# A change to a kernel

A Trainium2 kernel in raw Bass. Each change is traced through the code before it is run; then its result is given, and at the end why.

## The inputs

From the reference program:

~~~python
D_MODEL = 1024
BATCH = 1
SEQ = 1024
DEPTH = 2
N_MEM = 256
D_MAIN = D_MODEL
N_POOL_GROUPS = 4
POOL_WINDOWS = (2, 4, 8, 16)
POOL_GROUP = D_MAIN // N_POOL_GROUPS
FOX_HEADS = 16
FOX_HEAD_DIM = D_MAIN // FOX_HEADS
MEM_HEADS = 4
MEM_HEAD_DIM = 128
D_MEM = MEM_HEADS * MEM_HEAD_DIM
D_MIX = D_MAIN + D_MEM
D_IN = 2 * D_MIX
N_A = DEPTH // 2
N_B = DEPTH - N_A
Q_BLOCK = 128
ALPHA = (2 * DEPTH) ** 0.25
BETA = (8 * DEPTH) ** -0.25
LN_EPS = 1e-5
DEPTH_2 = 1
MIX_WIDTH = D_MODEL
GMLP_WIDTH = MIX_WIDTH // 2
RWKV_WIDTH = MIX_WIDTH - GMLP_WIDTH
HEAD_DIM = 64
GMLP_HEADS = GMLP_WIDTH // HEAD_DIM
RWKV_HEADS = RWKV_WIDTH // HEAD_DIM
CHUNK = 128
DECAY_LORA = 32
ICLR_LORA = 32
GATE_LORA = 96
RWKV_PROJ = 3 * RWKV_WIDTH + DECAY_LORA + ICLR_LORA + GATE_LORA
IN_WIDTH = 2 * GMLP_WIDTH + RWKV_PROJ
N_GROUPS = 4
EXPERTS_PER_GROUP = 8
N_EXPERTS = N_GROUPS * EXPERTS_PER_GROUP
TOP_K = 2
EXPERT_HIDDEN = 512
MOE_BLOCK = 128
RMS_EPS = 1e-6
GN_EPS = 64e-5
def setup_inputs(seed=0):
    out = dict(first_inputs(seed))
    for name, value in second_inputs(seed + 1).items():
        if name != "x":
            out[name + "_2"] = value
    return out
def setup_inputs(seed=0):
    import zlib
    import numpy as np
    out = dict(_drawn_inputs(seed))
    spreads = {}
    factors = {'mem': 2.888,
     'w_mem_kv': 2.747,
     'pool_scale': 3.359,
     'ada_b_2': 4.137,
     'norm1_g_2': 3.245,
     'gmlp_ln_w_2': 8.0,
     'gmlp_ln_b_2': 8.0,
     'gmlp_bs_2': 3.234,
     'rwkv_w2_2': 8.0,
     'rwkv_k_k_2': 21.809,
     'rwkv_k_a_2': 4.827,
     'rwkv_gn_w_2': 8.0,
     'rwkv_gn_b_2': 39.903,
     'norm2_g_2': 3.248,
     'router_group_b_2': 8.0,
     'router_expert_b_2': 25.15}
    for name, (base, spread) in spreads.items():
        noise = np.random.default_rng([zlib.crc32(name.encode()), seed]).standard_normal(out[name].shape)
        drawn = base * np.exp(spread * noise) if base else spread * noise
        out[name] = __import__('jax').numpy.asarray(drawn.astype(out[name].dtype))
    for name, factor in factors.items():
        out[name] = (out[name] * factor).astype(out[name].dtype)
    return out
~~~

## The kernel

This version passes the check below. Parts that the changes do not touch are left out, as marked.

~~~python
import math
from contextlib import ExitStack
import concourse.bass as bass
from concourse import mybir
F32 = mybir.dt.float32
F32R = mybir.dt.float32r
BF16 = mybir.dt.bfloat16
I32 = mybir.dt.int32
U32 = mybir.dt.uint32
ALU = mybir.AluOpType
ACT = mybir.ActivationFunctionType
X = mybir.AxisListType.X
P = 128
D = 1024
S = 1024
NT = S // P
ND = D // P
HALF = 512
NH = S // HALF
# ... lines 20 to 26 left out
MEM_HEADS = 4
MEM_SCALE = 128.0 ** -0.5
NY = ND + MEM_HEADS
GATE0 = NY
POOL_WINDOWS = (2, 4, 8, 16)
# ... lines 32 to 37 left out
        self.banks, self.full, self.free = banks, full, free
# ... lines 39 to 42 left out
        before = self.n - len(self.banks)
        return self.banks[self.at[key] % len(self.banks)], (before if before > 0 else None)
    def next(self):
        before = self.n + 1 - len(self.banks)
        return self.banks[self.n % len(self.banks)], (before if before > 0 else None)
    def nth(self, key):
        return self.at[key] + 1
# ... lines 50 to 53 left out
        self.sem, self.n = sem, 0
# ... lines 55 to 60 left out
        self.nc, self.ctx = nc, ctx
        self.of_stage = None
    def sem(self, name):
        if self.of_stage is None:
            return self.ctx.enter_context(self.nc.semaphore(name))
        self.of_stage.append(self.nc.alloc_semaphore(name=name))
        return self.of_stage[-1]
# ... lines 68 to 73 left out
    def sb(self, name, shape, dt=F32, ctx=None, **options):
        return (ctx or self.ctx).enter_context(self.nc.sbuf_tensor(name, shape, dt, **options))
# ... lines 76 to 78 left out
def keep_warm(nc, E, pe, ring, n):
    bank, free = ring.next()
    wait(pe, ring.free, free)
    for _ in range(n):
        nc.tensor.matmul(bank[:, 0:P], E.ident[:], E.ident[:], start=True, stop=True)
class SplitX:
    def __init__(self, nc, E, name):
        self.nc, self.E = nc, E
        self.hi_set = E.sem(name + "_x_hi_set")
    def round(self, act):
        for d in range(ND):
            self.nc.scalar.copy(self.E.x_hi[:, d, :], self.E.xT[:, d, :]).then_inc(self.hi_set, 1)
    def rest(self, dve):
        E = self.E
        for d in range(ND):
            dve.wait_ge(self.hi_set, d + 1)
            self.nc.vector.tensor_tensor(E.x_lo[:, d, :], E.xT[:, d, :], E.x_hi[:, d, :].bitcast(F32), ALU.subtract)
class SplitProducts:
    def __init__(self, nc, E, name, st, used):
        self.nc, self.E, self.used = nc, E, used
        self.slots = [E.sb(f"{name}_{i}", [P, ND, P], ctx=st) for i in range(2)]
# ... lines 100 to 122 stand in the diff
            last = self.nc.tensor.matmul(bank[:], lo[:, d, :], E.x_hi[:, d, cols], start=False, stop=(d == ND - 1))
        return last
def stage_constants(nc, E, A):
    with ExitStack() as st:
# ... lines 127 to 132 left out
        turned = Ring(E.banks[0:4], E.sem("turn_full"), E.sem("turn_free"))
        turned2 = Ring(E.banks[4:8], E.sem("turn2_full"), E.sem("turn2_free"))
# ... lines 135 to 138 left out
        with nc.Block() as block:
            @block.sync
            def _(sp):
                sp.dma_start(mem_rows[:], A["mem"].rearrange("o (m p) d -> p (o m) d", p=P)).then_inc(mem_landed, 16)
                xv = A["x"].rearrange("o (t p) d -> p (o t) d", p=P)
                sp.dma_start(x_rows[:, 0:4, :], xv[:, 0:4, :]).then_inc(x_landed, 16)
                sp.dma_start(x_rows[:, 4:8, :], xv[:, 4:8, :]).then_inc(x_landed2, 16)
                sp.dma_start(E.pool_scale[:], A["pool_scale_cols"]).then_inc(small_landed, 16)
                sp.dma_start(E.b_forget[:], A["b_forget"].rearrange("(h o) -> h o", o=1)).then_inc(small_landed, 16)
# ... lines 148 to 153 stand in the diff
                nc.gpsimd.memset(E.ident[:], 0.0).then_inc(id_set, 1)
                nc.gpsimd.memset(E.causal[:], 0.0).then_inc(id_set, 1)
                pool.wait_ge(id_set, 2)
                nc.gpsimd.affine_select(out=E.ident[:], in_=E.ident[:], compare_op=ALU.not_equal, fill=1.0, base=0,
                                        pattern=[[-1, P]], channel_multiplier=1).then_inc(id_set, 1)
                nc.gpsimd.affine_select(out=E.causal[:], in_=E.causal[:], compare_op=ALU.is_ge, fill=MASKED, base=0,
                                        pattern=[[-1, P]], channel_multiplier=1).then_inc(id_set, 1)
                for g, w in enumerate(POOL_WINDOWS):
                    nc.gpsimd.iota(E.icount[:, g, :], pattern=[[1, PAD]], base=1, channel_multiplier=0,
                                   allow_small_or_imprecise_dtypes=True).then_inc(const_set, 1)
# ... lines 164 to 189 left out
            def _(act):
                evacuate(act, nc.scalar.copy, turned, 0)
            @block.vector
            def _(dve):
                link = Chain(E.dve_chain)
                link.n = E.chain_n
                dve.wait_ge(const_set, len(POOL_WINDOWS))
                for g, w in enumerate(POOL_WINDOWS):
                    link(dve, nc.vector.tensor_scalar(E.icount[:, g, :], E.icount[:, g, :], float(w), None, ALU.min))
                link(dve, nc.vector.reciprocal(E.icount[:], E.icount[:]))
                link(dve, nc.vector.memset(E.ones[:], 1.0))
                link(dve, nc.vector.memset(E.eps_ln[:], LN_EPS))
                link(dve, nc.vector.memset(E.eps_rms[:], RMS_EPS))
                link(dve, nc.vector.memset(E.eps_gn[:], GN_EPS))
                evacuate(dve, nc.vector.tensor_copy, turned2, 1)
                E.chain_n = link.n
def stage_memory_kv(nc, E, A):
    with ExitStack() as st:
        halves, landed = E.kv_w, E.kv_landed
        ring = Ring(E.banks, E.sem("mkv_full"), E.sem("mkv_free"))
        split = SplitX(nc, E, "kv")
        with nc.Block() as block:
            @block.tensor
            def _(pe):
                pe.wait_ge(landed[0], 16)
# ... lines 215 to 220 left out
                pe.wait_ge(landed[1], 16)
# ... lines 222 to 228 left out
            def _(act):
                split.round(act)
                for h in range(MEM_HEADS):
                    act.wait_ge(ring.full, ring.nth(("k", h)))
                    nc.scalar.copy(E.mkT[:, h, :], ring.bank(("k", h))[:, 0:N_MEM])
# ... lines 234 to 239 stand in the diff
class MemoryAttention:
    def __init__(self, nc, E, layer, ringA, ringD, st):
        self.nc, self.E, self.ringA, self.ringD = nc, E, ringA, ringD
# ... lines 243 to 275 left out
        for hf in range(NH):
# ... lines 277 to 302 left out
        for hf in range(NH):
# ... lines 304 to 325 left out
def stage_layer0(nc, E, A):
    with ExitStack() as st:
# ... lines 328 to 334 left out
        ringA = Ring(E.banks[0:4], E.sem("l0A_full"), E.sem("l0A_free"))
        ringD = Ring(E.banks[4:8], E.sem("l0D_full"), E.sem("l0D_free"))
        pm_set = E.sem("pm_set")
        attn = MemoryAttention(nc, E, 0, ringA, ringD, st)
        win = A["w_in"][0].rearrange("(c p) n -> p c n", p=P)
        G = len(POOL_WINDOWS)
# ... lines 341 to 346 left out
        def used(eng, n):
            kind, c, _ = order[n]
            ring = ringD if kind in "uq" else ringA
            eng.wait_ge(ring.full, ring.nth((kind, n // 6, c, NH - 1)))
        split = SplitProducts(nc, E, "w0", st, used)
# ... lines 352 to 363 left out
        with nc.Block() as block:
            @block.tensor
            def _(pe):
                def project(g):
                    for kind, c, col in order[6 * g:6 * g + 6]:
                        n = 6 * g + (("u", "u", "g", "g", "q", "m").index(kind) + (c if kind in "ug" else 0))
                        ring = ringD if kind in "uq" else ringA
                        for hf in range(NH):
# ... lines 372 to 378 stand in the diff
                    attn.scores(pe, g, qT)
                    if g + 1 < G:
# ... lines 381 to 393 left out
# ... lines 394 to 405 stand in the diff
            @block.scalar
            def _(act):
                def gates(g):
                    for kind, c in (("g", 0), ("g", 1), ("m", 0)):
                        for hf in range(NH):
                            key = (kind, g, c, hf)
                            act.wait_ge(ringA.full, ringA.nth(key))
                            to = E.yT[:, 2 * pool_of[g] + c if kind == "g" else ND + g, :]
                            nc.scalar.activation(to[:, hf * HALF:(hf + 1) * HALF], ringA.bank(key)[:], ACT.Silu).then_inc(ringA.free, 1)
                gates(0)
                for g in range(G):
                    attn.exps(act, g)
                    if g + 1 < G:
                        gates(g + 1)
                    attn.evacuate(act, g)
            @block.vector
            def _(dve):
# ... lines 423 to 427 left out
                def pool_mean(g, c):
# ... lines 429 to 435 left out
                    if g > 0 and c == 0:
                        dve.wait_ge(ringD.full, ringD.nth(("mix", g - 1, 1, NH - 1)))
# ... lines 438 to 465 left out
        self.nc, self.E, self.ring, self.rows_set, self.to, self.scale, self.shift = nc, E, ring, rows_set, to, scale, shift
        self.rows = [E.sb(f"{name}_rows{i}", [P, D], ctx=st) for i in range(2)]
# ... lines 468 to 503 left out
def stage_out(nc, E, A, layer, rows_in, rows_out, modulate=False, whole=NY):
# ... lines 505 to 513 stand in the diff
        wo_hi_set, wo_split, y_hi_set, y_split = (E.sem(x + n) for x in ("wo_hi_set", "wo_split", "y_hi_set", "y_split"))
# ... lines 515 to 517 left out
        mv = E.sb("ln_mv" + n, [P, 2], ctx=st)
        dev = E.sb("ln_dev" + n, [P, 1], ctx=st)
        rstd = E.sb("ln_rstd" + n, [P, 1], ctx=st)
        NX = 2 if SPLIT else 3
# ... lines 522 to 529 stand in the diff
        norm = NormTurn(nc, E, "n1", ringA, st, rows_set, E.xT, E.mod[:, ND:2 * ND], E.mod[:, 0:ND]) if modulate else None
        with nc.Block() as block:
            @block.tensor
            def _(pe):
                def turn(t):
# ... lines 535 to 538 left out
                    for h in range(2):
                        bank, free = ringA.take(("t", t, h))
                        wait(pe, ringA.free, free)
# ... lines 542 to 548 stand in the diff
                        bank, free = ringD.take(("y", t, hf))
                        wait(pe, ringD.free, free)
# ... lines 551 to 557 stand in the diff
                        if c == whole:
                            pe.wait_ge(y_split, t + 1)
# ... lines 560 to 566 stand in the diff
                                nc.tensor.matmul(banks[hf][:], hi, wo_lo[:, c, cols], start=False, stop=False)
# ... lines 568 to 573 stand in the diff
                turn(NT - 1)
                keep_warm(nc, E, pe, ringD, 10)
            @block.sync
            def _(sp):
                def load_x(t):
                    if t >= NX:
                        sp.wait_ge(stored[t % NX], 16 * (t // NX))
# ... lines 581 to 587 stand in the diff
                for t in range(NX):
# ... lines 589 to 594 left out
                if layer == 0:
# ... lines 596 to 601 stand in the diff
            def _(pool):
                for t in range(NT if SPLIT else 0):
                    cols = slice(t * P, (t + 1) * P)
                    if t >= 2:
                        pool.wait_ge(ringD.full, ringD.nth(("y", t - 2, 1)))
                    nc.gpsimd.tensor_copy(y_hi[t % 2][:], E.yT[:, whole:NY, cols]).then_inc(y_hi_set, 1)
                    pool.wait_ge(y_hi_set, t + 1)
                    nc.gpsimd.tensor_tensor(E.y_lo[:, whole:NY, cols], E.yT[:, whole:NY, cols], y_hi[t % 2][:].bitcast(F32),
                                            ALU.subtract).then_inc(y_split, 1)
            @block.scalar
            def _(act):
                for c in range(whole, NY):
                    if c % 2 == 0 or c == whole:
                        act.wait_ge(wo_landed[c // 2], 16)
                    nc.scalar.copy(wo_hi[:, c - whole, :], wo[:, c, :]).then_inc(wo_hi_set, 1)
                def evacuate(t):
# ... lines 618 to 620 left out
                    for h in range(2):
                        act.wait_ge(ringA.full, ringA.nth(("t", t, h)))
                        nc.scalar.copy(E.x_hi[:, 4 * h:4 * h + 4, t * P:(t + 1) * P],
                                       ringA.bank(("t", t, h)).rearrange("p (c n) -> p c n", c=4)).then_inc(x_hi_set, 1)
                for t in range(NT):
                    act.wait_ge(var_set, t + 1)
                    nc.scalar.activation(dev[:], mv[:, 1:2], ACT.Sqrt, bias=E.eps_ln[:]).then_inc(dev_set, 1)
# ... lines 628 to 633 left out
            def _(dve):
                link = Chain(E.dve_chain)
                link.n = E.chain_n
                def rest(t):
                    for h in range(2):
                        to = (slice(0, P), slice(4 * h, 4 * h + 4), slice(t * P, (t + 1) * P))
                        dve.wait_ge(x_hi_set, 2 * t + h + 1)
# ... lines 641 to 668 left out
class Forget:
    def __init__(self, nc, E, A, ring, room, st):
        self.nc, self.E, self.A, self.ring = nc, E, A, ring
# ... lines 672 to 675 left out
        self.landed, self.stored = E.sem("wf_landed"), E.sem("cum_stored")
        self.set = {x: E.sem(f"f_{x}_set") for x in ("hi", "split", "logit", "abs", "exp", "log", "ncum")}
    def load(self, sp):
        wf = self.A["w_kv_shared"].rearrange("(c p) n -> p c n", p=P)[:, :, 2 * D:2 * D + FOX_HEADS]
        sp.dma_start(self.wf[:], wf).then_inc(self.landed, 16)
# ... lines 681 to 683 left out
    def split(self, pool):
        nc = self.nc
        pool.wait_ge(self.landed, 16)
        nc.gpsimd.tensor_copy(self.wf_hi[:], self.wf[:]).then_inc(self.set["hi"], 1)
        pool.wait_ge(self.set["hi"], 1)
        nc.gpsimd.tensor_tensor(self.wf_lo[:], self.wf[:], self.wf_hi[:].bitcast(F32), ALU.subtract).then_inc(self.set["split"], 1)
    def logits(self, pe):
        nc, E = self.nc, self.E
        pe.wait_ge(self.set["split"], 1)
        for hf in range(NH):
# ... lines 694 to 711 left out
        for hf in range(NH):
# ... lines 713 to 723 left out
def stage_fox(nc, E, A):
    NP = FOX_HEADS // 2
    STEPS = NP * NT
    HQ = 2 * P
    with ExitStack() as st:
# ... lines 729 to 738 left out
        pT_hi, pT_lo = ([E.sb(f"fox_pT_{x}{j}", [P, NT, HQ], F32R, ctx=st) for j in range(2)] for x in ("hi", "lo"))
        y_lo = E.sb("fox_y_lo", [P, HQ], ctx=st)
# ... lines 741 to 746 left out
        ringP = Ring(E.banks[6:7], E.sem("foxP_full"), E.sem("foxP_free"))
# ... lines 748 to 750 left out
        win = A["w_in"][1].rearrange("(c p) n -> p c n", p=P)
        wkv = A["w_kv_shared"].rearrange("(c p) n -> p c n", p=P)
        pieces, loads = [], []
# ... lines 754 to 788 left out
        with nc.Block() as block:
            @block.tensor
            def _(pe):
                def project(k, d0, d1):
# ... lines 793 to 799 left out
                    hi, lo = w_hi[m % 2], w_lo[m % 2]
# ... lines 801 to 868 left out
            def _(sp):
# ... lines 870 to 878 left out
                for m in range(FIRST, len(loads)):
                    load_w(m)
# ... lines 881 to 886 stand in the diff
                nc.gpsimd.tensor_copy(causal[:], E.causal[:]).then_inc(mask_set, 1)
                for m in range(FIRST, len(loads)):
                    b = m % 2
                    pool.wait_ge(w_landed, 16 * (m - FIRST + 1))
                    pool.wait_ge(ringP.full, ringP.nth(last_of_load[m - 2]))
                    nc.gpsimd.tensor_copy(w_hi[b][:], land[:]).then_inc(w_hi_set, 1)
                    pool.wait_ge(w_hi_set, m - FIRST + 1)
                    nc.gpsimd.tensor_tensor(w_lo[b][:], land[:], w_hi[b][:].bitcast(F32), ALU.subtract).then_inc(w_split, 1)
            @block.scalar
            def _(act):
                def evacuate_piece(k):
                    kind, c, hf, _ = pieces[k]
                    act.wait_ge(ringP.full, ringP.nth((kind, c, hf)))
# ... lines 900 to 910 left out
                    ins.then_inc(ringP.free, 1)
# ... lines 912 to 1009 left out
def stage_memory_and_gates(nc, E, A, layer):
    n = f"{layer}"
    with ExitStack() as st:
        NW = 4
# ... lines 1014 to 1017 left out
        landed = E.w1_landed + [E.sem(f"wm_landed{i}") for i in range(2, NW)]
        w_hi_set, w_split = E.sem("wm_hi_set"), E.sem("wm_split")
        qT = [E.sb(f"mem_qT{i}", [P, S], ctx=st) for i in range(2)]
        ringA = Ring(E.banks[0:4], E.sem("mA_full"), E.sem("mA_free"))
        ringD = Ring(E.banks[4:8], E.sem("mD_full"), E.sem("mD_free"))
# ... lines 1023 to 1031 left out
        ahead = [("fox_q", 0), ("fox_k", 0)]
        wkv = A["w_mem_kv"][layer].rearrange("(c p) n -> p c n", p=P)
        win = A["w_in"][layer].rearrange("(c p) n -> p c n", p=P)
# ... lines 1035 to 1038 left out
        with nc.Block() as block:
            @block.tensor
            def _(pe):
# ... lines 1042 to 1054 left out
                def project(h):
                    for k, kind in enumerate("qm"):
                        m = KV + 2 * h + k
                        pe.wait_ge(w_split, m - KV + 1)
                        hi, lo = w_hi[m % 2], w_lo[m % NW]
# ... lines 1060 to 1091 left out
            def _(sp):
                def load(m):
                    kind, h = (order + ahead)[m]
                    if m >= NW:
                        used(sp, m - NW)
                    if kind == "fox_q":
                        src = win[:, :, 0:P]
                    elif kind == "fox_k":
                        src = A["w_kv_shared"].rearrange("(c p) n -> p c n", p=P)[:, :, 0:P]
                    elif kind in "kv":
                        src = wkv[:, :, (h + (MEM_HEADS if kind == "v" else 0)) * P:(h + 1 + (MEM_HEADS if kind == "v" else 0)) * P]
                    else:
                        col = (ND if kind == "q" else GATE0 + ND) + h
                        src = win[:, :, col * P:(col + 1) * P]
                    sp.dma_start(w[m % NW][:], src).then_inc(landed[m % NW], 16)
# ... lines 1107 to 1131 left out
            def _(pool):
                forget.split(pool)
                for m in range(KV, len(order + ahead)):
                    k = m - KV
                    pool.wait_ge(landed[m % NW], 16 * (m // NW + 1))
                    if k >= 2:
                        used(pool, m - 2)
                    nc.gpsimd.tensor_copy(w_hi[m % 2][:], w[m % NW][:]).then_inc(w_hi_set, 1)
                    pool.wait_ge(w_hi_set, k + 1)
                    nc.gpsimd.tensor_tensor(w_lo[m % NW][:], w[m % NW][:], w_hi[m % 2][:].bitcast(F32), ALU.subtract).then_inc(w_split, 1)
# ... lines 1142 to 1200 left out
GW = 512
RW = 512
# ... lines 1203 to 1206 left out
LORA, GATE_LORA = 32, 96
# ... lines 1208 to 1211 left out
class Modulation:
# ... lines 1213 to 1218 left out
        self.nc, self.E, self.A, self.ring = nc, E, A, ring
        self.w = [E.sb(f"ada_{i}", [P, self.HD_, HALF], ctx=st) for i in range(2)]
        self.landed = [E.sem(f"ada_landed{i}") for i in range(2)]
# ... lines 1222 to 1225 left out
        self.rows = [E.sb(f"gate_rows{i}", [P, HALF], ctx=st) for i in range(2)]
        self.small, self.stored = E.sem("ada_small"), E.sem("gates_stored")
# ... lines 1228 to 1230 left out
        A, gain = self.A, self.gain
        for to, src in ((self.c_cols[:], A["c_2_cols"]), (self.b[:], A["ada_b_2_cols"]),
                        (gain[:, 0:ND], A["norm1_g_2_cols"]), (gain[:, ND:2 * ND], A["norm2_g_2_cols"])):
# ... lines 1234 to 1236 left out
        for hf in range(2):
            g0 = self.GATES[2 * i + hf] * HALF
            sp.dma_start(self.rows[hf][:], self.A["ada_b_2"][0:1, g0:g0 + HALF].broadcast_to([P, HALF])).then_inc(self.b_landed[hf], 16)
    def load(self, sp, m):
        g, half = m // 2, m % 2
        if m >= 2:
            sp.wait_ge(self.summed, m - 1)
        wv = self.A["ada_w_2"][0].rearrange("(c p) n -> p c n", p=P)
        sp.dma_start(self.w[half][:], wv[:, half * self.HD_:(half + 1) * self.HD_, g * HALF:(g + 1) * HALF]).then_inc(self.landed[half], 16)
    def store(self, sp, i):
        for hf in range(2):
# ... lines 1248 to 1254 left out
        V, to = self.nc.vector, self.sum[g % self.SUMS][:]
# ... lines 1256 to 1273 left out
        nc, E, part = self.nc, self.E, self.sum[g % self.SUMS]
# ... lines 1275 to 1284 left out
        V, E, ring = self.nc.vector, self.E, self.ring
# ... lines 1286 to 1295 left out
    def gains(self, dve, link):
        V, E, ring = self.nc.vector, self.E, self.ring
        dve.wait_ge(ring.free, ring.nth(("ada", self.NG - 1)))
        for i in range(2):
# ... lines 1300 to 1313 stand in the diff
        LORAS = ((0, 2 * LORA), (2 * LORA, GATE_LORA))
        mu_x = [E.sb(f"mu_x{i}", [n, 1], ctx=st) for i, (_, n) in enumerate(LORAS)]
        xwa = E.sb("xwa", [2 * LORA, S], ctx=st)
# ... lines 1317 to 1324 left out
        full = E.sb("m_full", [P, P], ctx=st)
# ... lines 1326 to 1343 left out
        ringA = Ring(E.banks[0:4], E.sem("rwA_full"), E.sem("rwA_free"))
        ringD = Ring(E.banks[4:8], E.sem("rwD_full"), E.sem("rwD_free"))
# ... lines 1346 to 1350 left out
        w_in = A["w_in_2"][0].rearrange("(c p) n -> p c n", p=P)
        win = w_in[:, :, 2 * GW:]
# ... lines 1353 to 1382 left out
        with nc.Block() as block:
            @block.tensor
            def _(pe):
                def take(ring, key):
                    bank, free = ring.take(key)
# ... lines 1388 to 1395 stand in the diff
                            for d in range(ND):
                                last = nc.tensor.matmul(bank[0:n, :], wl[:, d, lo:lo + n], E.hT[:, d, hf * HALF:(hf + 1) * HALF],
# ... lines 1398 to 1408 left out
                def small_(c):
                    pe.wait_ge(S_["lora"], 1)
                    pe.wait_ge(S_["tanh"], 1)
                    pe.wait_ge(small, 16 * E.n_small)
# ... lines 1413 to 1451 left out
                def a_part(c):
                    aT, bT, kT, rT = at, bt, k, r[c % 2]
                    for name, left, right in (("ab", bT, aT), ("X", aT, bT), ("ak", kT, aT), ("rb", bT, rT), ("rk", kT, rT)):
                        banks = [take(ringD, (name, c, j)) for j in range(2)]
# ... lines 1456 to 1543 left out
                keep_warm(nc, E, pe, ringA, 10)
# ... lines 1545 to 1551 stand in the diff
                                (kac, A["rwkv_k_a_2_cols"]), (rkc, A["rwkv_r_k_2_cols"])):
                    sp.dma_start(to, src).then_inc(small, 16)
                    n += 1
                assert n == E.n_small
                def load(m):
                    if m >= NW:
                        sp.wait_ge(ringA.full, ringA.nth((KIND[(m - NW) % 3], (m - NW) // 3, 1)))
                    col = (m % 3) * RW + (m // 3) * P
                    sp.dma_start(w[m % NW][:], win[:, :, col:col + P]).then_inc(w_landed[m % NW], 16)
                turns = iter(units)
                def load_uv(q):
                    if q > 0:
                        sp.wait_ge(ringA.full, ringA.nth(("uv", q - 1, NT - 1)))
                    sp.dma_start(w_uv[:], w_in[:, :, q * UVW:(q + 1) * UVW]).then_inc(uv_landed, 16)
# ... lines 1566 to 1880 left out
N_GROUPS, PER_GROUP = 4, 8
EXPERTS = N_GROUPS * PER_GROUP
# ... lines 1883 to 1889 left out
def stage_mix(nc, E, A, rows_in, rows_out, normed_out, y_slots):
# ... lines 1891 to 1893 left out
    with ExitStack() as st:
        sb = lambda name, shape, dt=F32: E.sb(name, shape, dt, ctx=st)
# ... lines 1896 to 1904 left out
        STREAMS = ("n", "mt", "uv", "qt", "yi", "v")
        stream = {x: [sb(f"s_{x}{i}", [P, 2 * GW if x == "uv" else 512]) for i in range(2)] for x in STREAMS}
        landed = {x: [E.sem(f"s_{x}_landed{i}") for i in range(2)] for x in STREAMS}
# ... lines 1908 to 1913 left out
        yT_hi, yT_lo = ([sb(f"y2T_{x}{i}", [P, ND, P], F32R) for i in range(2)] for x in ("hi", "lo"))
# ... lines 1915 to 1920 left out
        small = E.sem("mix_small")
# ... lines 1922 to 1929 left out
        ringA = Ring(E.banks[0:4], E.sem("mixA_full"), E.sem("mixA_free"))
        ringD = Ring(E.banks[4:8], E.sem("mixD_full"), E.sem("mixD_free"))
# ... lines 1932 to 2067 left out
                    sp.wait_ge(sems["rows"], t + 1)
# ... lines 2069 to 2115 left out
            def _(pool):
                nc.gpsimd.memset(zeros[:], 0.0).then_inc(zeros_set, 1)
                pool.wait_ge(w_landed["ws"], 16)
                nc.gpsimd.affine_select(out=ws[:], in_=ws[:], compare_op=ALU.is_ge, fill=0.0, base=0,
                                        pattern=[[0, H], [-1, P]], channel_multiplier=1).then_inc(sems["tril"], 1)
# ... lines 2121 to 2239 left out
                        V.tensor_tensor(yT_lo[t % 2][:, c4, :], ringA.bank(("yT", t, h)).rearrange("p (c n) -> p c n", c=4),
                                        yT_hi[t % 2][:, c4, :].bitcast(F32), ALU.subtract).then_inc(ringA.free, 1)
# ... lines 2242 to 2254 left out
                    ins.then_inc(sems["rows"], 1)
# ... lines 2256 to 2282 left out
SPLIT_PIECES = ("g0", "g1", "u0", "d0", "d1")
def stage_experts(nc, E, A, normed, y_slots):
    NR = N_GROUPS + EXPERTS
    with ExitStack() as st:
        sb = lambda name, shape, dt=F32: E.sb(name, shape, dt, ctx=st)
# ... lines 2288 to 2290 left out
        best, gprob, first, top0, top1, top2, over, at, den = (sb(x, [P, NT]) for x in ("best", "gprob", "first", "top0", "top1", "top2", "over", "at_", "den"))
# ... lines 2292 to 2296 left out
        before = sb("before", [P, P])
# ... lines 2298 to 2302 left out
        PIECE = ND * EH // 2
        land = {x: sb("land_" + x, [P, PIECE]) for x in SPLIT_PIECES}
        whole = [sb(f"land_u1_{i}", [P, PIECE]) for i in range(2)]
        w_hi, w_lo = ({x: sb(f"{h}_{x}", [P, PIECE], F32R) for x in SPLIT_PIECES} for h in ("hi", "lo"))
# ... lines 2307 to 2316 left out
        landed, hi_set, lo_set = ({x: E.sem(f"{n}_{x}") for x in SPLIT_PIECES} for n in ("landed", "hi_set", "lo_set"))
# ... lines 2318 to 2320 left out
        O = {x: E.sem("over_" + x) for x in steps + ("hi_set", "lo_set", "xg_landed", "y_stored", "through")}
# ... lines 2322 to 2354 left out
        with nc.Block() as block:
# ... lines 2356 to 2365 left out
                def load(x, b):
                    need(sp, lo_set[x], b)
                    sp.dma_start(chunks(land[x][:], x), piece_of(x, expert(b))).then_inc(landed[x], 16)
# ... lines 2369 to 2420 left out
            def _(pe):
# ... lines 2422 to 2499 left out
                def further(j):
                    split = lambda x: pe.wait_ge(O["lo_set"], j * len(SPLIT_PIECES) + SPLIT_PIECES.index(x) + 1)
# ... lines 2502 to 2545 left out
            def _(act):
# ... lines 2547 to 2551 left out
                def hi(x, b):
# ... lines 2553 to 2592 left out
            def _(dve):
# ... lines 2594 to 2601 left out
                def lo(x, b):
# ... lines 2603 to 2738 left out
        sb = lambda name, shape, dt=F32: E.sb(name, shape, dt, ctx=st)
# ... lines 2740 to 2749 left out
            def _(sp):
                sp.dma_start(gain[:], A["final_norm_g_2"].rearrange("(o d) -> o d", o=1).broadcast_to([P, D])).then_inc(rows_landed, 16)
                for t in range(NT):
                    sp.dma_start(x[t][:], rows_in[t * P:(t + 1) * P, :]).then_inc(x_in[t], 16)
                for t in range(NT):
                    sp.wait_ge(ready, t + 1)
                    sp.dma_start(A["out"][0, t * P:(t + 1) * P, :], x[t][:]).then_inc(E.out_stored, 16)
                sp.wait_ge(E.out_stored, 16 * NT)
            @block.gpsimd
            def _(pool):
                for t in range(NT):
                    for k in range(TOP_K):
                        nc.gpsimd.indirect_dma_start(y[k][t][:], None, y_slots[:, :],
                                                     bass.IndirectOffsetOnAxis(ap=E.slot[k][:, t:t + 1], axis=0)).then_inc(y_in[t], 16)
            @block.scalar
            def _(act):
                for t in range(NT + 1):
                    if t < NT:
                        act.wait_ge(y_in[t], 32)
                        nc.scalar.activation(y[0][t][:], y[0][t][:], ACT.Copy, scale=E.weight[0][:, t:t + 1]).then_inc(weighted, 1)
                    if t >= 1:
                        act.wait_ge(scaled, t)
                        nc.scalar.activation(sq[:], x[t - 1][:], ACT.Square, accum_out=ss[:, t - 1:t]).then_inc(sq_set, 1)
                        act.wait_ge(sq_set, t)
                        nc.scalar.activation(dev[:, t - 1:t], ss[:, t - 1:t], ACT.Sqrt, bias=E.eps_rms[:], scale=1.0 / D).then_inc(dev_set, 1)
# ... lines 2775 to 2794 left out
def build_program(nc, A):
    with ExitStack() as ctx:
        E = Env(nc, ctx)
        E.psum = ctx.enter_context(nc.psum_tensor("psum", [P, 8 * HALF], F32))
        E.banks = [E.psum[:, i * HALF:(i + 1) * HALF] for i in range(8)]
        E.dve_chain = E.sem("dve_chain")
# ... lines 2801 to 2806 stand in the diff
        x2_rows = nc.dram_tensor("x2_rows", (S, D), F32, kind="Internal").ap()
# ... lines 2808 to 2811 left out
        E.ident = E.sb("ident", [P, P])
        E.ones = E.sb("ones", [P, P])
        E.eps_ln = E.sb("eps_ln", [P, 1])
        E.eps_rms = E.sb("eps_rms", [P, 1])
        E.eps_gn = E.sb("eps_gn", [P, 1])
        E.mod = E.sb("mod", [P, 6 * ND])
        E.causal = E.sb("causal", [P, P])
        E.icount = E.sb("icount", [P, len(POOL_WINDOWS), PAD])
        E.pool_scale = E.sb("pool_scale", [P, ND])
        E.b_forget = E.sb("b_forget_col", [FOX_HEADS, 1])
        E.gates = nc.dram_tensor("gate_rows_dram", (P, 2 * D), F32, kind="Internal").ap()
        E.v_dram, E.yi_dram = (nc.dram_tensor(x, (P, NT, RW), F32, kind="Internal").ap() for x in ("v_rows", "yi_rows"))
        E.uv_dram = nc.dram_tensor("uv_rows_dram", (P, NT, 2 * GW), F32, kind="Internal").ap()
        E.mt_dram, E.n_dram, E.qt_dram = (nc.dram_tensor(x, (P, NPAIR * S), F32, kind="Internal").ap() for x in ("mt", "n", "qt"))
# ... lines 2826 to 2839 stand in the diff
                    E.kv_w = [E.sb(f"mkv_w{i}", [P, ND, HALF], ctx=kv, side="right") for i in range(2)]
                    E.run(stage_constants, A)
                    split = ExitStack()
                    E.x_hi, E.x_lo = halves("x0", split)
                    E.run(stage_memory_kv, A)
# ... lines 2845 to 2850 stand in the diff
                    E.w1 = [E.sb(f"w1_{i}", [P, ND, P], ctx=raw, side="right") for i in range(2)]
                E.w1_lo = [E.sb(f"w1_lo{i}", [P, ND, P], F32R, ctx=split, side="right") for i in range(2)]
                E.run(stage_out, A, 0, x0_rows, x1_rows)
                E.w1_hi = [E.sb(f"w1_hi{i}", [P, ND, P], F32R, ctx=split, side="right") for i in range(2)]
# ... lines 2855 to 2857 left out
            modulated = ExitStack()
            E.xT = far("hT", modulated)
# ... lines 2860 to 2865 stand in the diff
            E.xg = E.sb("xg", [GATE_LORA, S], ctx=second)
            E.rw = E.sb("rw", [P, ND, N_GROUPS + EXPERTS], ctx=second)
            E.rb = E.sb("rb", [P, N_GROUPS + EXPERTS], ctx=second)
# ... lines 2869 to 2884 left out
    arrays, A = {}, {}
# ... lines 2886 to 2896 left out
        A[name] = nc.dram_tensor(f"in_{name}", a.shape, _mybir.dt.from_np(a.dtype), kind="ExternalInput").ap()
# ... lines 2898 to 2901 left out
~~~

## The check

Each version is built for the chip and then run in the instruction-level simulator with its race detector on. The run must end, and the outputs must be finite and agree with the reference within bounds. A version can fail by a data race, a semaphore race, a deadlock, NaN or inf, wrong values, a read of memory that it has not written, or a refusal by the build. The simulator fills memory that was never written with NaN and refuses most reads of bytes that still belong to an earlier tile.

## Change 1, to the kernel above

~~~diff
--- before.py
+++ after.py
@@ -100,23 +100,27 @@
         self.landed = [E.sem(f"{name}_landed{i}") for i in range(2)]
         self.hi, self.lo = ([E.sb(f"{name}_{x}{i}", [P, ND, P], F32R, ctx=st) for i in range(2)] for x in ("hi", "lo"))
         self.hi_set, self.split = E.sem(name + "_hi_set"), E.sem(name + "_split")
+        self.ahead = len(E.w0_hi)
     def load(self, sp, n, src):
-        if n >= 2:
-            sp.wait_ge(self.split, n - 1)
+        if n >= self.ahead + 2:
+            sp.wait_ge(self.split, n - self.ahead - 1)
         sp.dma_start(self.slots[n % 2][:], src).then_inc(self.landed[n % 2], 16)
-    def split_weights(self, pool, end, start=0):
-        for n in range(start, end):
+    def split_weights(self, pool, end):
+        for n in range(self.ahead, end):
             b = n % 2
-            if n >= 2:
+            if n >= self.ahead + 2:
                 self.used(pool, n - 2)
-            pool.wait_ge(self.landed[b], 16 * (n // 2 + 1))
+            pool.wait_ge(self.landed[b], 16 * ((n - self.ahead) // 2 + 1))
             self.nc.gpsimd.tensor_copy(self.hi[b][:], self.slots[b][:]).then_inc(self.hi_set, 1)
-            pool.wait_ge(self.hi_set, n + 1)
+            pool.wait_ge(self.hi_set, n - self.ahead + 1)
             self.nc.gpsimd.tensor_tensor(self.lo[b][:], self.slots[b][:], self.hi[b][:].bitcast(F32), ALU.subtract).then_inc(self.split, 1)
     def project(self, pe, bank, n, hf):
         E, cols = self.E, slice(hf * HALF, (hf + 1) * HALF)
-        pe.wait_ge(self.split, n + 1)
-        hi, lo = self.hi[n % 2], self.lo[n % 2]
+        if n < self.ahead:
+            hi, lo = E.w0_hi[n], E.w0_lo[n]
+        else:
+            pe.wait_ge(self.split, n - self.ahead + 1)
+            hi, lo = self.hi[n % 2], self.lo[n % 2]
         for d in range(ND):
             self.nc.tensor.matmul(bank[:], hi[:, d, :], E.x_hi[:, d, cols], start=(d == 0), stop=False)
             self.nc.tensor.matmul(bank[:], hi[:, d, :], E.x_lo[:, d, cols], start=False, stop=False)
@@ -148,6 +152,10 @@
                 wv = A["w_mem_kv"][0].rearrange("(c p) n -> p c n", p=P)
                 for i in range(2):
                     sp.dma_start(E.kv_w[i][:], wv[:, :, i * HALF:(i + 1) * HALF]).then_inc(E.kv_landed[i], 16)
+                win = A["w_in"][0].rearrange("(c p) n -> p c n", p=P)
+                for i in range(2):
+                    col = (2 * (len(POOL_WINDOWS) - 1) + i) * P
+                    sp.dma_start(E.w0[i], win[:, :, col:col + P]).then_inc(E.w0_landed[i], 16)
                 sp.wait_ge(small_landed, 32)
             @block.gpsimd
             def _(pool):
@@ -234,6 +242,14 @@
                 for m in range(NM):
                     act.wait_ge(ring.full, ring.nth(("v", m)))
                     nc.scalar.copy(E.mv[:, m, :], ring.bank(("v", m))[:])
+            @block.gpsimd
+            def _(pool):
+                hi_set = E.sem("w0_first_hi_set")
+                for i in range(2):
+                    pool.wait_ge(E.w0_landed[i], 16)
+                    nc.gpsimd.tensor_copy(E.w0_hi[i], E.w0[i]).then_inc(hi_set, 1)
+                    pool.wait_ge(hi_set, i + 1)
+                    nc.gpsimd.tensor_tensor(E.w0_lo[i], E.w0[i], E.w0_hi[i].bitcast(F32), ALU.subtract)
             @block.vector
             def _(dve):
                 split.rest(dve)
@@ -372,7 +388,6 @@
                             bank, free = ring.take((kind, g, c, hf))
                             wait(pe, ring.free, free)
                             split.project(pe, bank, n, hf).then_inc(ring.full, 1)
-                keep_warm(nc, E, pe, ringD, 28)
                 project(0)
                 for g in range(G):
                     pe.wait_ge(ringD.free, ringD.nth(("q", g, 0, 1)))
@@ -394,12 +409,18 @@
             @block.sync
             def _(sp):
                 for n, (kind, c, col) in enumerate(order):
-                    split.load(sp, n, win[:, :, col * P:(col + 1) * P])
+                    if n >= split.ahead:
+                        split.load(sp, n, win[:, :, col * P:(col + 1) * P])
                     if n % 6 == 1:
                         g = n // 6
                         if g > 1:
                             sp.wait_ge(ringD.full, ringD.nth(("mix", g - 2, 1, NH - 1)))
                         sp.dma_start(pool_w[g % 2][:], A["pool_w"][0, pool_of[g]].rearrange("(k p) d -> p k d", p=P)).then_inc(pool_w_landed[g % 2], 16)
+                wo_rows = A["w_out"][0].rearrange("(c p) n -> p c n", p=P)
+                sp.wait_ge(ringA.full, ringA.nth(("s", G - 1, NT // 2 - 1)))
+                sp.dma_start(E.wo_first[0], wo_rows[:, 0, :]).then_inc(E.wo_first_landed[0], 16)
+                sp.wait_ge(ringD.full, ringD.nth(("o", G - 1, NH - 1)))
+                sp.dma_start(E.wo_first[1], wo_rows[:, 1, :]).then_inc(E.wo_first_landed[1], 16)
             @block.gpsimd
             def _(pool):
                 split.split_weights(pool, len(order))
@@ -505,9 +526,12 @@
     n = f"{layer}"
     with ExitStack() as st:
         SPLIT = NY - whole
-        with ExitStack() as raw:
-            wo = E.sb("wo" + n, [P, NY, D], ctx=raw)
-        wo_lo = E.sb("wo_lo" + n, [P, NY, D], F32R, ctx=st)
+        if layer == 0:
+            wo = E.sb("wo0", [P, NY, D], ctx=st)
+            wo_landed = [None] + [E.sem(f"wo_landed{n}_{i}") for i in range(1, 6)]
+        else:
+            wo, wo_landed = E.wo1, E.wo1_landed
+            wo_lo = E.sb("wo_lo1", [P, NY, D], F32R, ctx=st, side="right")
         if SPLIT:
             wo_hi = E.sb("wo_hi" + n, [P, SPLIT, D], F32R, ctx=st)
             y_hi = [E.sb(f"y_hi{n}_{i}", [P, SPLIT, P], F32R, ctx=st) for i in range(2)]
@@ -522,8 +546,7 @@
         xs = [E.sb(f"x_tile{n}_{i}", [P, D], ctx=st) for i in range(NX)]
         x_landed = [E.sem(f"x_tile_landed{n}_{i}") for i in range(NX)]
         stored = [E.sem(f"x_stored{n}_{i}") for i in range(NX)]
-        wo_landed = [E.sem(f"wo_landed{n}_{i}") for i in range(6)]
-        ln_landed, x_hi_set = E.sem("ln_landed" + n), E.sem("out_x_hi_set" + n)
+        ln_landed, x_hi_set, whole_used = E.sem("ln_landed" + n), E.sem("out_x_hi_set" + n), E.sem("whole_used" + n)
         var_set, dev_set, rows_set = E.sem("var_set" + n), E.sem("dev_set" + n), E.sem("rows_set" + n)
         ringD = Ring(E.banks[0:4], E.sem("outD_full" + n), E.sem("outD_free" + n))
         ringA = Ring(E.banks[4:8], E.sem("outA_full" + n), E.sem("outA_free" + n))
@@ -542,7 +565,6 @@
                         for c in range(4):
                             last = nc.tensor.transpose(bank[:, c * P:(c + 1) * P], xs[t % NX][:, (4 * h + c) * P:(4 * h + c + 1) * P], E.ident[:])
                         last.then_inc(ringA.full, 1)
-                keep_warm(nc, E, pe, ringD, 17)
                 for t in range(NT):
                     banks = []
                     for hf in range(2):
@@ -551,7 +573,9 @@
                         banks.append(bank)
                     for c in range(NY):
                         first, final = c == 0, c == NY - 1
-                        if t == 0 and c < whole and c % 2 == 0:
+                        if t == 0 and layer == 0 and c < 2:
+                            pe.wait_ge(E.wo_first_landed[c], 16)
+                        elif t == 0 and c < whole and c % 2 == 0:
                             pe.wait_ge(wo_landed[c // 2], 16)
                         if t == 0 and c >= whole:
                             pe.wait_ge(wo_split, c - whole + 1)
@@ -560,7 +584,8 @@
                         for hf in range(2):
                             cols = slice(hf * HALF, (hf + 1) * HALF)
                             if c < whole:
-                                last = nc.tensor.matmul(banks[hf][:], E.yT[:, c, t * P:(t + 1) * P], wo[:, c, cols], start=first, stop=final)
+                                rows = E.wo_first[c][:, cols] if layer == 0 and c < 2 else wo[:, c, cols]
+                                last = nc.tensor.matmul(banks[hf][:], E.yT[:, c, t * P:(t + 1) * P], rows, start=first, stop=final)
                             else:
                                 hi, w_hi = y_hi[t % 2][:, c - whole, :], wo_hi[:, c - whole, cols]
                                 nc.tensor.matmul(banks[hf][:], hi, w_hi, start=first, stop=False)
@@ -568,6 +593,8 @@
                                 last = nc.tensor.matmul(banks[hf][:], E.y_lo[:, c, t * P:(t + 1) * P], w_hi, start=False, stop=final)
                             if final:
                                 last.then_inc(ringD.full, 1)
+                        if layer == 1 and t == NT - 1 and c == whole - 1:
+                            last.then_inc(whole_used, 1)
                     if t > 0:
                         turn(t - 1)
                 keep_warm(nc, E, pe, ringD, 30 if modulate else 14)
@@ -581,7 +608,7 @@
                         sp.wait_ge(ringA.full, ringA.nth(("t", t - NX, 1)))
                     sp.dma_start(xs[t % NX][:], rows_in[t * P:(t + 1) * P, :]).then_inc(x_landed[t % NX], 16)
                 wv = A["w_out"][layer].rearrange("(c p) n -> p c n", p=P)
-                for i in range(6):
+                for i in range(1, 6 if layer == 0 else 0):
                     sp.dma_start(wo[:, 2 * i:2 * i + 2, :], wv[:, 2 * i:2 * i + 2, :]).then_inc(wo_landed[i], 16)
                 sp.dma_start(gain[:], A["ln_g"][layer:layer + 1, :].broadcast_to([P, D])).then_inc(ln_landed, 16)
                 sp.dma_start(shift[:], A["ln_b"][layer:layer + 1, :].broadcast_to([P, D])).then_inc(ln_landed, 16)
@@ -596,6 +623,10 @@
                     wkv = A["w_mem_kv"][1].rearrange("(c p) n -> p c n", p=P)
                     for i in range(2):
                         sp.dma_start(E.w1[i][:], wkv[:, :, i * P:(i + 1) * P]).then_inc(E.w1_landed[i], 16)
+                else:
+                    win = A["w_in_2"][0].rearrange("(c p) n -> p c n", p=P)
+                    sp.wait_ge(whole_used, 1)
+                    sp.dma_start(E.w_lora[:], win[:, :, 2 * GW + 3 * RW:2 * GW + 3 * RW + 2 * LORA + GATE_LORA]).then_inc(E.w_lora_landed, 16)
                 for i in range(NX):
                     sp.wait_ge(stored[i], 16 * ((NT - 1 - i) // NX + 1))
             @block.gpsimd
@@ -881,6 +912,10 @@
                     if loads[m] == ("v", loads[m][1]) and loads[m][1] > 0:
                         for j in range(2):
                             load_ncum(2 * loads[m][1] + j)
+                wo_rows = A["w_out"][1].rearrange("(c p) n -> p c n", p=P)
+                sp.wait_ge(ringP.full, ringP.nth(tuple(pieces[-1][:3])))
+                for i in range(6):
+                    sp.dma_start(E.wo1[:, 2 * i:2 * i + 2, :], wo_rows[:, 2 * i:2 * i + 2, :]).then_inc(E.wo1_landed[i], 16)
             @block.gpsimd
             def _(pool):
                 nc.gpsimd.tensor_copy(ident[:], E.ident[:]).then_inc(mask_set, 1)
@@ -1300,14 +1335,13 @@
             m = E.mod[:, (1 + 3 * i) * ND:(2 + 3 * i) * ND]
             link(dve, V.scalar_tensor_tensor(m, m, 1.0, self.gain[:, i * ND:(i + 1) * ND], ALU.add, ALU.mult))
 def stage_rwkv_pairs(nc, E, A):
-    n0 = 3 * RW
     with ExitStack() as st:
         NW = 3
         w = [E.sb(f"wr_{i}", [P, ND, P], ctx=st) for i in range(NW)]
         w_landed = [E.sem(f"wr_landed{i}") for i in range(NW)]
-        wl = E.sb("w_lora", [P, ND, 2 * LORA + GATE_LORA], ctx=st)
+        wl = E.w_lora
         wa2 = E.sb("wa2", [2 * LORA, RW], ctx=st)
-        small, wl_landed = E.sem("rwkv_small"), E.sem("w_lora_landed")
+        small = E.sem("rwkv_small")
         cols = E.sb("rwkv_cols", [P, 12 + 4 * 6], ctx=st)
         mu, w0c, a0c, kkc, kac, rkc = (cols[:, 0:12], *(cols[:, 12 + 4 * i:16 + 4 * i] for i in range(5)))
         ka1 = cols[:, 32:36]
@@ -1388,8 +1422,7 @@
                     wait(pe, ring.free, free)
                     return bank
                 def lora():
-                    keep_warm(nc, E, pe, ringA, 20)
-                    pe.wait_ge(wl_landed, 16)
+                    pe.wait_ge(E.w_lora_landed, 16)
                     for i, (lo, n) in enumerate(LORAS):
                         for hf in range(NH):
                             bank = take(ringA, ("lora", i, hf))
@@ -1545,7 +1578,6 @@
             @block.sync
             def _(sp):
                 n = 0
-                sp.dma_start(wl[:], win[:, :, n0:n0 + 2 * LORA + GATE_LORA]).then_inc(wl_landed, 16)
                 for to, src in ((wa2[of_w, :], A["rwkv_w2_2"][0]), (wa2[of_a, :], A["rwkv_a2_2"][0]),
                                 (mu, A["mu_main_cols"]), (mu_x[0][of_w, :], A["mu_w_col"]), (mu_x[0][of_a, :], A["mu_a_col"]), (mu_x[1][:], A["mu_g_col"]),
                                 (w0c, A["rwkv_w0_2_cols"]), (a0c, A["rwkv_a0_2_cols"]), (kkc, A["rwkv_k_k_2_cols"]),
@@ -2801,6 +2833,10 @@
         E.chain_n = 0
         E.kv_landed = [E.sem(f"mkv_landed{i}") for i in range(2)]
         E.out_stored = E.sem("out_stored")
+        E.w0_landed = [E.sem(f"w0_first_landed{i}") for i in range(2)]
+        E.wo_first_landed = [E.sem(f"wo_first_landed{i}") for i in range(2)]
+        E.wo1_landed = [E.sem(f"wo1_ahead_landed{i}") for i in range(6)]
+        E.w_lora_landed = E.sem("w_lora_ahead_landed")
         E.w1_landed = [E.sem(f"w1_landed{i}") for i in range(2)]
         E.ncum_rows = nc.dram_tensor("ncum_rows", (FOX_HEADS, S), F32, kind="Internal").ap()
         x1_rows = nc.dram_tensor("x1_rows", (S, D), F32, kind="Internal").ap()
@@ -2826,14 +2862,21 @@
         E.n_small, E.n_masks = 11, 1
         far = lambda name, st: E.sb(name, [P, ND, S], ctx=st, side="right")
         halves = lambda name, st: [E.sb(name + n, [P, ND, S], F32R, ctx=st) for n in ("_hi", "_lo")]
+        with ExitStack() as later:
+            E.sb("logits_place", [P, NT, N_GROUPS + EXPERTS], ctx=later)
+            E.w_lora = E.sb("w_lora", [P, ND, 2 * LORA + GATE_LORA], ctx=later)
         with ExitStack() as first:
             with ExitStack() as whole:
                 E.yT = E.sb("yT", [P, NY, S], ctx=whole)
             E.y_lo = E.sb("yT_lo", [P, NY, S], F32R, ctx=first)
+            block_of = lambda tile, c: tile[:, c, :].rearrange("p (d n) -> p d n", d=ND)
+            E.w0, E.w0_lo = ([block_of(tile, i) for i in range(2)] for tile in (E.yT, E.y_lo))
+            E.w0_hi = [block_of(E.y_lo, 2 + i) for i in range(2)]
             with ExitStack() as memory:
                 E.memT = E.sb("memT", [P, ND, N_MEM], ctx=memory)
                 E.mkT = E.sb("mkT", [P, MEM_HEADS, N_MEM], ctx=memory)
                 E.mv = E.sb("mv", [P, NM, HALF], ctx=memory)
+                E.wo_first = [tile[:].rearrange("p a n -> p (a n)") for tile in (E.mkT, E.mv)]
                 with ExitStack() as whole:
                     E.xT = far("x0T", whole)
                     kv = ExitStack()
@@ -2845,6 +2888,9 @@
                     kv.close()
                 with split:
                     E.run(stage_layer0, A)
+                with ExitStack() as raw:
+                    far("hT_place", raw)
+                    E.wo1 = E.sb("wo1", [P, NY, D], ctx=raw, side="right")
                 split = ExitStack()
                 E.x_hi, E.x_lo = (E.sb("x1" + n, [P, ND, S], F32R, ctx=split, side="right") for n in ("_hi", "_lo"))
                 with ExitStack() as raw:
@@ -2860,6 +2906,7 @@
             E.run(stage_out, A, 1, x1_rows, x2_rows, modulate=True, whole=2)
         E.logits = E.sb("logits", [P, NT, N_GROUPS + EXPERTS])
         with ExitStack() as second:
+            E.sb("w_lora_kept", [P, ND, 2 * LORA + GATE_LORA], ctx=second)
             E.bonus = E.sb("bonus", [P, NT, 2 * NPAIR], ctx=second)
             E.carry = E.sb("carry", [P, NPAIR, NC], ctx=second)
             E.ident2 = E.sb("ident2", [P, HD], ctx=second)
~~~

### Trace

1. The hunks, in order.
- `SplitProducts`: `self.ahead` (2). `load`, `split_weights` and `project` shift their counts by 2, and blocks 0 and 1 come from `E.w0_hi` and `E.w0_lo`.
- `stage_constants`: two DMAs of `w_in[0]` columns into `E.w0[i]`, semaphores `E.w0_landed`.
- `stage_memory_kv`: a Pool block splits `E.w0` into hi and lo, semaphore `w0_first_hi_set`.
- `stage_layer0`: a `keep_warm` goes. Loads start at n = 2. Two DMAs go into `E.wo_first` (the bytes of `mkT` and `mv`).
- `stage_out`: `wo` is local for layer 0 and `E.wo1` for layer 1. `wo_lo1` is on the right. New `whole_used`, new waits, the load range changed, `w_lora` loaded in layer 1.
- `stage_fox`: six DMAs into `E.wo1`.
- `stage_rwkv_pairs`: `wl` becomes `E.w_lora`; its load and a `keep_warm` go.
- `build_program`: 11 lasting semaphores and placeholder allocations for `w_lora`, `wo1`, `w_lora_kept`.

2. Addresses of `E.w0`. `E.yT` is allocated in `whole`, which closes before `E.y_lo` is allocated, both `[P, NY, S]` of 4 bytes. So `y_lo` lies on `yT`, chunk on chunk. `w0[i]` is chunk i, `w0_lo[i]` is the same chunk i, and `w0_hi[i]` is chunk 2+i. Does the split destroy its source early? Pool copies chunk i to chunk 2+i, waits `hi_set` for i+1, then subtracts element for element in place. For i = 0 it touches chunks 0 and 2; for i = 1, chunks 1 and 3. Nothing is overwritten before its read. Each view is 1024 elements as 8 x 128, matching `win[:, :, col:col + P]`. GpSimd works on SBUF only here, which is legal, and the hi and lo outputs are F32R.

3. Who orders the split before PE? `E.w0_landed[i]` gets one 16, and Pool waits 16. The subtraction carries no increment, and PE reads the result in `stage_layer0`, another `nc.Block`. `SplitX.rest` writes `x_lo` without an increment as well, for the same later reader, so the boundary of a block must order engines. The boundary code is not printed; no printed line contradicts this.

4. Counts in `SplitProducts`, blocks 2 to 23.
- n = 2: no wait in `load`, slot 0, `landed[0]` = 16. Pool waits 16*((0)//2+1) = 16 and `hi_set` >= 1. PE waits `split` >= 1.
- n = 3: `landed[1]` 16, `hi_set` 2, `split` 2.
- n = 4: `load` waits `split` >= 1, which is block 2, the previous occupant of slot 0. Pool calls `used(pool, 2)` and waits `landed[0]` >= 32.
- n = 12: the load waits for `split` 9, block 10. Pool waits 16*6 = 96, the sixth load of slot 0.
- n = 23: the load waits for 20, block 21. Pool waits 16*11 = 176 on slot 1; blocks 3, 5, ..., 23 are eleven loads. PE waits 22.
All agree. The `n % 6 == 1` load of `pool_w` stays outside the new condition, so n = 1 still issues it.

5. Are blocks 0 and 1 the right columns, and do they live long enough? The prefetch uses col = 6 + i, the group with index 3. `order` and `pool_of` are left out; the printed lines do not settle this. If `pool_of[0]` is 3, `gates(0)` writes chunks 6, 7 and 8, and chunks 0 to 3 are written only for the last two groups. ACT waits on `ringA.full` of those later projections. PE finishes MATMULs in program order, by the Trainium skill's TensorE page, so blocks 0 and 1 were read by then.

6. `E.wo_first`. `mkT` is 4 x 256 and `mv` is 2 x 512, so both flatten to 1024 columns, the width of `wo_rows[:, 0, :]`. The first load waits for the last score key of g = 3, the second for the last `"o"` key. Scores are the readers of `mkT` and outputs the readers of `mv`; PE order covers the earlier reads. The key's last index, `NT // 2 - 1` = 3, suits four score banks, but the lines that take it are left out. `memory` stays open over `stage_out` 0, where PE waits 16 on each semaphore before c = 0 and c = 1. Both operands there are F32.

7. `stage_out`, layer 0. `range(1, 6)` loads chunks 2 to 11 on semaphores 1 to 5; index 0 is None. PE uses `wo_first_landed` for c = 0 and 1, then `wo_landed[1]` at c = 2, up to `wo_landed[5]` at c = 10. Is None ever waited on? No: the ACT loop is `range(12, 12)`. `wo_lo` is not defined, and its printed reader is in the `else` of `c < whole`, never reached with whole = 12.

8. `stage_out`, layer 1. The range is `range(1, 0)`, empty. PE at c = 0 waits `wo1_landed[0]`; ACT waits indices 1 to 5 at even c from 2. All six are incremented in `stage_fox`.

9. Is `wo1` safe to fill during `stage_fox`? On the right side it sits behind 32 KiB of `hT_place`, so at 32 to 80 KiB from the edge. Live there: `x1_hi` 0–32, `x1_lo` 32–64, `w1_lo` 64–72, `w1_hi` 72–80. `w1` itself was closed in `raw`. So the load covers exactly `x1_lo` and the two weight pairs, readers being the fox projections. The wait is `ringP.full` for `pieces[-1]`, the last projection. By PE order all projections are complete, and Pool's writes of those weights precede the PE reads. `x1_hi` is not touched.

10. Does `wo_lo1` land on `wo1`? At `stage_out` 1 the right side holds `hT`, 32 KiB, then `wo_lo1`, 48 KiB: the same address, so the split is in place, for c >= 2. Chunks 0 and 1 are read through `wo` and not overwritten. Moving these 48 KiB from left to right leaves the total unchanged.

11. `w_lora`. `logits_place` is 8*36*4 = 1152 bytes, `w_lora` 8*160*4 = 5120, so it occupies 1152 to 6271 from where `yT` starts. `yT` chunks 0 and 1 cover 0 to 8191, and `y_lo` is used from chunk 2, byte 8192. The sync queue waits `whole_used` >= 1, raised by the c = 1, second-half matmul at t = 7. That is the last read of chunks 0 and 1: `y_hi` and `y_lo` are built from `whole:NY`. Could the wait deadlock? All x tiles have been requested before it, and PE at t = 7 does not need later work from that queue.

12. After `first` closes, `E.logits` takes the first 1152 bytes and `w_lora_kept` the next 5120, so the loaded bytes are reserved. The source columns, 2*GW + 3*RW onward, equal the old `win` offset plus `n0`. PE waits `E.w_lora_landed` >= 16. The reservation adds 5 KiB to later stages in `second`, except `stage_rwkv_pairs`, whose own `w_lora` of the same size goes; their total cannot be formed from the printed lines.

13. The removed `keep_warm` calls use `ring.next()`, which does not advance n, and raise nothing. Their only wait was on `free`, which `take` repeats. No count moves.

14. Weighing. No printed line gives a race, a missing increment or a bad shape. The riskiest access is the `wo1` load over live `x1_lo` and `w1` halves, closed by `sp.wait_ge(ringP.full, ringP.nth(tuple(pieces[-1][:3])))`. What remains open is the unseen `order`/`pool_of`, the score key, and space in `second`. The forecast is a pass.

Verdict before the run: it passes the check (chance of passing: 80 in 100).

### Result

The version passed the check. It also gave the right result on a Trainium2 chip.

## Why change 1 passed

A near version read memory that it had not written, or went out of bounds:

~~~text
RuntimeError: Attempt to read data for sbuf tensor w_lora_kept (id: 139) accessed memory that's potentially conflicting with
  - w_lora (line 75, 
~~~

From that version to this one:

~~~diff
--- before.py
+++ after.py
@@ -389,5 +389,4 @@
                             wait(pe, ring.free, free)
                             split.project(pe, bank, n, hf).then_inc(ring.full, 1)
-                keep_warm(nc, E, pe, ringD, 28)
                 project(0)
                 for g in range(G):
@@ -567,5 +566,4 @@
                             last = nc.tensor.transpose(bank[:, c * P:(c + 1) * P], xs[t % NX][:, (4 * h + c) * P:(4 * h + c + 1) * P], E.ident[:])
                         last.then_inc(ringA.full, 1)
-                keep_warm(nc, E, pe, ringD, 17)
                 for t in range(NT):
                     banks = []
@@ -629,5 +627,5 @@
                     win = A["w_in_2"][0].rearrange("(c p) n -> p c n", p=P)
                     sp.wait_ge(whole_used, 1)
-                    sp.dma_start(E.w_lora[:], win[:, :, 3 * RW:3 * RW + 2 * LORA + GATE_LORA]).then_inc(E.w_lora_landed, 16)
+                    sp.dma_start(E.w_lora[:], win[:, :, 2 * GW + 3 * RW:2 * GW + 3 * RW + 2 * LORA + GATE_LORA]).then_inc(E.w_lora_landed, 16)
                 for i in range(NX):
                     sp.wait_ge(stored[i], 16 * ((NT - 1 - i) // NX + 1))
@@ -1425,5 +1423,4 @@
                     return bank
                 def lora():
-                    keep_warm(nc, E, pe, ringA, 20)
                     pe.wait_ge(E.w_lora_landed, 16)
                     for i, (lo, n) in enumerate(LORAS):
@@ -2910,5 +2907,5 @@
         E.logits = E.sb("logits", [P, NT, N_GROUPS + EXPERTS])
         with ExitStack() as second:
-            E.w_lora = E.sb("w_lora_kept", [P, ND, 2 * LORA + GATE_LORA], ctx=second)
+            E.sb("w_lora_kept", [P, ND, 2 * LORA + GATE_LORA], ctx=second)
             E.bonus = E.sb("bonus", [P, NT, 2 * NPAIR], ctx=second)
             E.carry = E.sb("carry", [P, NPAIR, NC], ctx=second)
~~~

The access most easily broken is the read of `w_lora`, which is loaded in one stage and read in another after the allocator has moved on. `E.w_lora[:]` is filled during layer 1 of `stage_out`, under the handle `w_lora`. Its placeholder stands after `logits_place` (8*36*4 = 1152 bytes) and takes 8*160*4 = 5120 bytes.

Later `E.logits` takes the 1152 bytes and `E.sb("w_lora_kept", ...)` reserves the 5120. Because the result is not assigned, `wl = E.w_lora` still names the tensor that the DMA wrote. The near version assigned it, so the read went through `w_lora_kept` while the bytes belonged to `w_lora`. The message names exactly that pair. The deciding rule stands in the check, and the message fits it: the simulator refuses most reads, through one tensor, of bytes that still belong to another. The reservation only keeps other tensors off the bytes.

Before the load, `sp.wait_ge(whole_used, 1)` follows the last read of chunks 0 and 1 of `yT`, bytes 0 to 8191.

The near version also loaded from column 3*RW = 1536 of the full `w_in_2`. The correct start is 2*GW + 3*RW = 2560, since `win` in `stage_rwkv_pairs` begins at 2*GW. The wrong columns were never compared with the reference, as the refused read ended the run first.

The trace in hindsight. The forecast was right. Steps 11 and 12 decided it for `w_lora`: they place it at bytes 1152 to 6271, order its load behind `whole_used`, and match its columns to the old offset. Step 12 did not say under which name the bytes are written and read, the point on which the near version failed; step 14 ranked the `wo1` load as riskiest instead. Step 3 rested on unprinted block-boundary code, step 5 on `order` and `pool_of`, step 6 on the lines that take the score keys, and steps 9 to 11 partly on left-out allocations and loads. The pass settles the open doubts about the columns of blocks 0 and 1, the score key and space in `second`.

To carry over. When a load is moved ahead into bytes that a later allocation reserves again, check that the reader uses the handle the DMA wrote, and that column offsets are recounted against the view used at the new place.
